# A change to a kernel

A Trainium2 kernel in raw Bass. Each change is traced through the code before it is run; then its result is given, and at the end why.

## The inputs

From the reference program:

~~~python
D_MODEL = 2048
BATCH = 1
SEQ = 256
DEPTH = 1
DEC_BATCH = 8
DEC_SEQ = 8
PAST_LEN = 256
PAGE_SIZE = 128
F32 = jnp.float32
N_META = 16
RMS_EPS = 1e-6
M_H = 4
M_DK = 128
M_DV = 256
M_CHUNK = 64
F_BIAS_INIT = 3.0
A_H = 8
A_DH = 128
IDX_H = 16
IDX_D = 64
TOPK_MAX = 256
Q_BLOCK = 128
REL_BUCKETS = 32
REL_MAX_DIST = 128
PEER_H = 8
PEER_DQ = 256
N_KEYS = 128
N_EXPERTS = N_KEYS * N_KEYS
PEER_TOPK = 16
PEER_BLOCK = 128
IN_SPLITS = (M_H * M_DK, M_H * M_DK, M_H * M_DV, M_H * M_DV, M_H, M_H,
             A_H * A_DH, A_H * A_DH, A_H * A_DH, IDX_H * IDX_D, IDX_D, IDX_H)
P_IN = sum(IN_SPLITS)
MIX = M_H * M_DV + A_H * A_DH
kernel_name = 'mlstm_dsa_peer_hybrid_step'
_drawn_inputs = setup_inputs
def setup_inputs(seed: int = 0) -> dict:
    key = jax.random.key(seed)
    ks = jax.random.split(key, 24)
    n_pages = PAST_LEN // PAGE_SIZE
    n_used = DEC_BATCH * n_pages
    n_pool = n_used + max(1, n_used // 4)
    def nrm(k, shape, s):
        return jax.random.normal(k, shape, F32) * s
    page_table = jax.random.permutation(ks[8], n_pool)[:n_used].reshape(DEC_BATCH, n_pages).astype(jnp.int32)
    return {
        'x_prompt': nrm(ks[0], (BATCH, SEQ, D_MODEL), 1.0),
        'x_sample': nrm(ks[1], (DEC_BATCH, DEC_SEQ, D_MODEL), 1.0),
        'cache_k': nrm(ks[2], (DEPTH, n_pool, PAGE_SIZE, A_H, A_DH), 1.0),
        'cache_v': nrm(ks[3], (DEPTH, n_pool, PAGE_SIZE, A_H, A_DH), 1.0),
        'cache_kidx': nrm(ks[4], (DEPTH, n_pool, PAGE_SIZE, IDX_D), 1.0),
        'state_C': nrm(ks[5], (DEPTH, DEC_BATCH, M_H, M_DK, M_DV), 0.1),
        'state_n': nrm(ks[6], (DEPTH, DEC_BATCH, M_H, M_DK), 0.1),
        'state_m': nrm(ks[7], (DEPTH, DEC_BATCH, M_H), 1.0),
        'page_table': page_table,
        'meta_tokens': nrm(ks[9], (N_META, D_MODEL), 1.0),
        'rel_bias': nrm(ks[10], (REL_BUCKETS, A_H), 0.5),
        'final_norm_g': 1.0 + nrm(ks[11], (D_MODEL,), 0.02),
        'norm1_g': 1.0 + nrm(ks[12], (DEPTH, D_MODEL), 0.02),
        'w_in': nrm(ks[13], (DEPTH, D_MODEL, P_IN), D_MODEL ** -0.5),
        'b_i': nrm(ks[14], (DEPTH, M_H), 0.1),
        'b_f': F_BIAS_INIT + nrm(ks[15], (DEPTH, M_H), 0.1),
        'mh_norm_g': 1.0 + nrm(ks[16], (DEPTH, M_H * M_DV), 0.02),
        'w_out': nrm(ks[17], (DEPTH, MIX, D_MODEL), MIX ** -0.5),
        'norm2_g': 1.0 + nrm(ks[18], (DEPTH, D_MODEL), 0.02),
        'peer_wq': nrm(ks[19], (DEPTH, D_MODEL, PEER_H * PEER_DQ), D_MODEL ** -0.5),
        'peer_k1': nrm(ks[20], (DEPTH, PEER_H, N_KEYS, PEER_DQ // 2), (PEER_DQ // 2) ** -0.5),
        'peer_k2': nrm(ks[21], (DEPTH, PEER_H, N_KEYS, PEER_DQ // 2), (PEER_DQ // 2) ** -0.5),
        'peer_u': nrm(ks[22], (DEPTH, N_EXPERTS, D_MODEL), D_MODEL ** -0.5),
        'peer_v': nrm(ks[23], (DEPTH, N_EXPERTS, D_MODEL), PEER_H ** -0.5),
    }
def setup_inputs(seed=0):
    import zlib
    import numpy as np
    out = dict(_drawn_inputs(seed))
    spreads = {}
    factors = {'final_norm_g': 8.423, 'b_f': 8.0, 'mh_norm_g': 3.107, 'norm2_g': 3.274}
    for name, (base, spread) in spreads.items():
        noise = np.random.default_rng([zlib.crc32(name.encode()), seed]).standard_normal(out[name].shape)
        drawn = base * np.exp(spread * noise) if base else spread * noise
        out[name] = __import__('jax').numpy.asarray(drawn.astype(out[name].dtype))
    for name, factor in factors.items():
        out[name] = (out[name] * factor).astype(out[name].dtype)
    return out
~~~

## The kernel

This version passes the check below. Parts that the changes do not touch are left out, as marked.

~~~python
from contextlib import ExitStack
import numpy as np
import concourse.bass as bass
from concourse import mybir
ALU = mybir.AluOpType
ACT = mybir.ActivationFunctionType
F32 = mybir.dt.float32
I32 = mybir.dt.int32
U32 = mybir.dt.uint32
FR = mybir.dt.float32r
AX_X = mybir.AxisListType.X
P = 128
D = 2048
KC = D // P
META, SEQ, SB, ST = 16, 256, 8, 8
TP = META + SEQ
TS = SB * ST
# ... lines 18 to 21 left out
IH, ID = 16, 64
# ... lines 23 to 25 left out
KS = PAST + ST
QW = AH * ST // 2
QG = AH // 2 * (QW + ST)
NK = 128
PH, PK = 8, 16
BUCKETS = 32
# ... lines 32 to 42 left out
NO_META = {*range(J_MQ, J_MQ + 4), *range(J_MO, J_MO + 8), *range(J_AQ, J_AQ + 8), *range(J_IQ, J_IQ + 8)}
NAT = [(0, 128), (128, 128), (256, 16), (TP, TS)]
XTILES = [(0, 128), (128, 128), (256, 80)]
NTILES = [(0, 128), (128, 128), (256, 64)]
# ... lines 47 to 52 stand in the diff
POINTS_B = 2 * KC + 3 + 4 + 2 * KC + 1 + 8
LD = 256
SMALL_LOADS = 11
SM_W = (128, 80)
SM = 208
def bucket_of(rel):
    rel = np.maximum(rel, 0)
    half = BUCKETS // 2
    nf = np.maximum(rel, 1).astype(np.float32)
    scale = np.float32(np.log(128 / half))
    large = half + (np.log(nf / np.float32(half)).astype(np.float32) / scale * np.float32(BUCKETS - half)).astype(np.int32)
    return np.where(rel < half, rel, np.minimum(large, BUCKETS - 1))
# ... lines 65 to 88 left out
    at, packed, col = {}, [], 0
    for name, a in out.items():
        at[name] = (col, a.shape)
# ... lines 92 to 94 left out
def plan_jobs():
    jobs = []
    for i in range(3):
        jobs += [("x", i, q) for q in range(KC // 4)]
    early = [(key, n % 8) for n, key in enumerate(jobs)] + [(("gcols",), 4), (("bias", 0), 5), (("bias", 1), 6)] + [(("bt", h), 4 + h % 4) for h in range(AH)]
    early += [(("wcol",), 4)] + [(("ix", *divmod(k, IH)), 4 + (k + 1) % 4) for k in range(2 * IH)]
    jobs = [("natki",)]
    jobs += [("nat", i, q) for i in range(4) for q in range(7)]
    jobs += [("cols",), ("n0",), ("bs",)]
    for h in range(MH):
        jobs += [("mR", h)] + [("mS", h, j) for j in range(3)]
        jobs += [("sR", h), ("sW", h), ("sS", h)]
        jobs += [("mN", h, 0), ("mN", h, 1), ("mC", h), ("sN", h), ("mT", h, 0), ("mT", h, 1)]
        for b in range(SB):
            jobs += [("sC", h, b)]
        jobs += [("sT", h)]
    jobs += [("nout",)]
    for i in range(2):
        jobs += [("wrep",)] if i else []
        for h in range(AH + 3):
            jobs += [("aL", i, h)] if h < AH else []
            jobs += [("sI", h)] if h < SB and i else []
            jobs += [("aP", i, h - 2)] if 2 <= h < AH + 2 else []
            jobs += [("sScore",)] if h == AH and i else []
            jobs += [("aO", i, h - 3)] if h >= 3 else []
    jobs = early + [(key, n % 8) for n, key in enumerate(jobs)]
    lane = 0
    for q in range(SB + 2):
        for key, at_ in (("sL", q), ("sP", q - 1)):
            if 0 <= at_ < SB:
                jobs.append(((key, at_), lane % 6))
                lane += 1
    jobs.append((("sQ",), lane % 6))
    jobs += [(("sO",), 6), (("sT2",), 5)]
    query_jobs = lambda t: [(("qt", t, 0), 0), (("qt", t, 1), 1), (("pS", t, 0), 2), (("qt", t, 2), 3), (("pS", t, 1), 0),
# ... lines 130 to 137 stand in the diff
    for n, (key, b) in enumerate(jobs):
        order[key], home[key], turn[key] = n, b, used[b]
        used[b] += 1
    return order, home, turn
def build(nc, a, o, consts, const_at):
# ... lines 143 to 145 left out
    def at(name, offset, shape, dt=F32):
        return nc.alloc_sbuf_tensor_at(name, shape, dt, offset=base + offset, align_bytes=4)
# ... lines 148 to 150 left out
    ROUNDS = [PH * PK, PH * PK, PH * PK // 2]
    FIRST = [0, PH * PK, 2 * PH * PK]
    TOTAL = sum(ROUNDS)
    COLS = [P, P, TS]
    def tile_of(r):
        t = 0 if r < FIRST[1] else 1 if r < FIRST[2] else 2
# ... lines 157 to 175 stand in the diff
                k, f = row % KC, row // KC
                if r < NW:
                    full_read(sp, 2 * KC - 1)
                else:
                    last = r - NW
# ... lines 181 to 203 stand in the diff
            sp.dma_start(h1[2][TS * n:TS * n + TS, :], xs).then_inc(S["xr_in"], 16)
        broadcast(gf, a["final_norm_g"], "gf_in")
        weight_rows(a["w_out"][0], 2)
        weight_rows(a["peer_wq"][0], 3)
# ... lines 208 to 210 left out
        for d in range(4):
            part = slice(512 * d, 512 * d + 512)
            sp.wait_ge(S["y_done"], 3 + d)
            out(ys[:, part], h1[2][0:TS, part])
    def tail_tensor(pe, open_bank, close, flip):
        def add_rows(r):
            t, j = tile_of(r)
            w = COLS[t]
            if j == 0:
                if t == 0:
                    banks_idle(pe, ("pS", 0, 3), range(4, 8))
                elif t == 1:
                    banks_idle(pe, ("pS", 2, 3), range(4))
                elif t == 2:
# ... lines 225 to 228 left out
            pe.wait_ge(row_in[r % NG], 16 * (r // NG + 1))
            for d in range(4):
                mm = pe.matmul(accs[t][d][0:w, :], diag[r % ND][:, 0:w], rows_in[r % NG][:, D + 512 * d:D + 512 * d + 512],
# ... lines 232 to 239 left out
        def query(t, q, what):
            b = open_bank((what, t, q))
            evacuated(pe, (("wq" if what == "qt" else "qt"), t, q))
            for n in range(4):
                part = slice((4 * q + n) * P, (4 * q + n + 1) * P)
                if what == "qt":
                    mm = flip(b[:, n * P:(n + 1) * P], qqn[t][:, part], P)
# ... lines 247 to 296 stand in the diff
                for k in range(KC):
                    r = 2 * KC * (part - 2) + KC * f + k
                    pe.wait_ge(wk_in[r % NW], 16 * (r // NW + 1))
                    for n in range(2):
                        for d in range(2):
                            mm = pe.matmul(outs[n][d][:], lhs[n][:, k, :], wk[r % NW][:, 512 * d:512 * d + 512], start=(k == 0), stop=(k == KC - 1))
                            if k == KC - 1:
                                close(mm)
                    if k < KC - 1:
                        mm.then_inc(S["wk_used"], 1)
                    beside()
        def project(g, beside):
# ... lines 309 to 311 left out
            product(2 * g, (mixB, mix2), beside)
            for _ in range(3):
                beside()
            for t in tiles:
                for q in range(4):
                    b = open_bank(("xt", t, q))
                    pe.wait_ge(S["x2n_done"], 4 * t + q + 1)
                    for n in range(4):
                        mm = flip(b[:, n * P:(n + 1) * P], x2n[t][:, (4 * q + n) * P:(4 * q + n + 1) * P], P)
                    close(mm)
# ... lines 322 to 330 stand in the diff
            beside()
            for t in tiles:
                for q, what in ((0, "qt"), (1, "qt"), (0, "pS"), (2, "qt"), (1, "pS"), (3, "qt"), (2, "pS"), (3, "pS")):
                    query(t, q, what)
                    if what == "pS":
                        beside()
        project(0, lambda: None)
        point, done = [0], [0]
        def beside():
            point[0] += 1
            while done[0] < rounds_by(point[0]) - 1:
                add_rows(done[0])
                done[0] += 1
        project(1, beside)
        while done[0] < TOTAL:
# ... lines 346 to 358 stand in the diff
            nc.scalar.activation(gate[t][:, h, :], gate[t][:, h, :], ACT.Exp, accum_out=gsum[t][:, h:h + 1]).then_inc(S["gate_exp"], 1)
        def row_squares(t):
            w = COLS[t]
            act.wait_ge(S["acc_done"], FIRST[t] + ROUNDS[t])
# ... lines 363 to 377 left out
        def evacuate(key, dst):
            b = take(act, key)
            give(nc.scalar.copy(dst, b[:] if len(dst.shape) == 2 else b[:].rearrange("p (n w) -> p n w", n=4)), key)
        def project(g, beside):
            tiles = ((0,), (1, 2))[g]
            def squares_of(t, d):
                evacuated(act, ("wo", t, d))
                part = slice(512 * d, 512 * d + 512)
                return nc.scalar.activation(x2n[t][:, part], h1[t][:, part], ACT.Square, accum_out=nst[t][:, d:d + 1])
            if g == 0:
                for n in range(3, KC):
                    weight_high(act, n)
# ... lines 390 to 392 left out
                for n in range(KC, KC + 2):
                    weight_high(act, n)
# ... lines 395 to 397 left out
            else:
                for f in range(2):
                    for _ in range(KC):
                        beside()
# ... lines 402 to 405 left out
            beside()
# ... lines 407 to 410 left out
            beside()
            beside()
            for t in tiles:
                for q in range(4):
                    if g:
                        evacuate(("xt", t, q), x2T[t][:, 4 * q:4 * q + 4, :])
                    else:
                        b = take(act, ("xt", 0, q))
                        nc.scalar.copy(lh[:, 4 * q:4 * q + 4, :], b[:].rearrange("p (n w) -> p n w", n=4)).then_inc(S["lhs_hi"], 1)
# ... lines 420 to 433 stand in the diff
                    for _ in range(KC):
                        beside()
                    if f == 0:
                        act.wait_ge(S["e_done"], PH)
                    for t in tiles:
                        for d in range(2 * f, 2 * f + 2):
                            evacuate(("wq", t, d), qqn[t][:, 512 * d:512 * d + 512])
            beside()
            for t in tiles:
                for q, what in ((0, "qt"), (1, "qt"), (0, "pS"), (2, "qt"), (1, "pS"), (3, "qt"), (2, "pS"), (3, "pS")):
                    evacuate((what, t, q), (x2T if what == "qt" else sc)[t][:, 4 * q:4 * q + 4, :])
                    if what == "pS":
                        beside()
# ... lines 447 to 449 left out
        gate_at = {HSTEPS * h - 1: (0, h) for h in range(1, PH)}
        for t in (1, 2):
            gate_at.update({POINTS_B + HSTEPS * (PH * (t - 1) + h) + 5: (t, h) for h in range(PH)})
        def beside():
            point[0] += 1
            while done[0] < min(rounds_by(point[0]), TOTAL):
                one_gelu(done[0])
                done[0] += 1
            if point[0] in gate_at:
                exp_gate(*gate_at[point[0]])
        project(1, beside)
        while done[0] < TOTAL:
            beside()
        nc.scalar.activation(nst[0][:, 6:7], ident[:, 0:1], ACT.Sqrt)
# ... lines 464 to 470 stand in the diff
            ids = expert2 if t == 2 else expert[t]
            for j in range(ROUNDS[t]):
# ... lines 473 to 478 stand in the diff
                                             in_offset=bass.IndirectOffsetOnAxis(ap=ids[:, j:j + 1], axis=0)).then_inc(row_in[r % NG], 16)
    def tail_vector(dve, link):
        rows3 = lambda v: v.rearrange("p (k a) -> p k a", a=1).to_broadcast([P, PK, PK])
        cols3 = lambda v: v.rearrange("p (a k) -> p a k", a=1).to_broadcast([P, PK, PK])
        def top_pair(tops, places, src):
            link(nc.vector.max(tops[:, 0:8], src))
            link(nc.vector.max_index(places[:, 0:8], tops[:, 0:8], src))
        def next_pair(tops, places, src):
            link(nc.vector.match_replace(src, tops[:, 0:8], src, GONE))
            link(nc.vector.max(tops[:, 8:16], src))
            link(nc.vector.max_index(places[:, 8:16], tops[:, 8:16], src))
        def key_of(n):
            link(nc.vector.tensor_tensor(equal[:], rows3(placef[:, n, :]), cols3(iota[:, 0:PK]), ALU.is_equal))
            link(nc.vector.tensor_tensor(equal[:], equal[:], cols3(bestf[:, n, :]), ALU.mult))
            link(nc.vector.tensor_reduce(slot[:, n, :], equal[:], AX_X, ALU.add))
        def head_step(t, h, u):
            if u < 2:
                if h % 2 == 0 and u == 0:
                    evacuated(dve, ("pS", t, h // 2))
                top_pair(best[:, u, :], besti[:, u, :], sc[t][:, 2 * h + u, :])
                next_pair(best[:, u, :], besti[:, u, :], sc[t][:, 2 * h + u, :])
            elif u == 2:
                link(nc.vector.tensor_tensor(cand[:].rearrange("p (k j) -> p k j", k=PK), rows3(best[:, 0, :]), cols3(best[:, 1, :]), ALU.add))
                link(nc.vector.tensor_copy(bestf[:], besti[:]))
                top_pair(sums, pair, cand[:])
            elif u == 3:
                next_pair(sums, pair, cand[:])
                nc.vector.tensor_tensor(gate[t][:, h, :], sums[:], sums[:, 0:1].to_broadcast([P, PK]), ALU.subtract).then_inc(S["best_done"], 1)
                link(nc.vector.tensor_scalar(place[:, 0, :], pair[:], 4, None, ALU.logical_shift_right))
                link(nc.vector.tensor_scalar(place[:, 1, :], pair[:], 15, None, ALU.bitwise_and))
                link(nc.vector.tensor_copy(placef[:], place[:]))
            elif u == 4:
                key_of(0)
# ... lines 512 to 520 stand in the diff
            for n in range(2):
                half = slice(TS * n, TS * n + TS)
                link(nc.vector.tensor_copy(gate2[half, :], flat[half, half]))
                ins = nc.vector.tensor_copy(expert2[half, :], expert[2][half, half])
            ins.then_inc(S["c_rows"], 1)
        def diagonal(r):
            t, j = tile_of(r)
            weight = gate[t][:].rearrange("p h k -> p (h k)") if t < 2 else gate2[:]
            src = ident if t < 2 else ident2[:]
# ... lines 530 to 532 left out
            nc.vector.tensor_scalar(diag[r % ND][:, 0:COLS[t]], src, dots[t % 2][:, j:j + 1], weight[:, j:j + 1], ALU.mult, ALU.mult).then_inc(S["diag_done"], 1)
        def row_mean(t):
# ... lines 535 to 537 left out
            nc.vector.tensor_scalar(ssq[0:w, 0:1], yst[0:w, 0:1], 1.0 / D, EPS, ALU.mult, ALU.add).then_inc(S["sums_ms"], 1)
        def row_out(t):
            w = COLS[t]
            dve.wait_ge(S["sums_rms"], t + 1)
            link(nc.vector.reciprocal(yst[0:w, 1:2], ssq[0:w, 0:1]))
            dve.wait_ge(S["gf_in"], 16)
            for d in range(4):
                part = slice(512 * d, 512 * d + 512)
                ins = nc.vector.scalar_tensor_tensor(h1[t][0:w, part], accs[t][d][0:w, :], yst[0:w, 1:2], gf[0:w, part], ALU.mult, ALU.mult)
                if t == 2 or d == 3:
                    ins.then_inc(S["y_done"], 1)
        def one_dot(r):
            t, j = tile_of(r)
            dve.wait_ge(row_in[r % NG], 16 * (r // NG + 1))
            u = rows_in[r % NG][:, 0:D]
            nc.vector.tensor_tensor_reduce(u, u, x2n[t][:], 1.0, 0.0, ALU.mult, ALU.add, dots[t % 2][:, j:j + 1]).then_inc(S["dot_done"], 1)
# ... lines 554 to 559 left out
        def project(g, beside):
            tiles = ((0,), (1, 2))[g]
            def add_input(t, d):
                part = slice(512 * d, 512 * d + 512)
                b = take(dve, ("wo", t, d))
                give(nc.vector.tensor_tensor(h1[t][:, part], h1[t][:, part], b[:], ALU.add), ("wo", t, d))
# ... lines 566 to 577 left out
            else:
                for f in range(2):
                    for _ in range(KC):
                        beside()
# ... lines 582 to 584 left out
            beside()
            dve.wait_ge(S["norm_sq"], g + 1)
            for t in tiles:
                link(nc.vector.tensor_reduce(nst[t][:, 5:6], nst[t][:, 0:4], AX_X, ALU.add))
                ins = nc.vector.tensor_scalar(nst[t][:, 4:5], nst[t][:, 5:6], 1.0 / D, EPS, ALU.mult, ALU.add)
            ins.then_inc(S["norm_ms"], 1)
            beside()
            dve.wait_ge(S["norm_rms"], g + 1)
            dve.wait_ge(S["g2_in"], 16)
            for t in tiles:
                link(nc.vector.reciprocal(nst[t][:, 5:6], nst[t][:, 4:5]))
                for q in range(4):
                    part = slice(512 * q, 512 * q + 512)
                    nc.vector.scalar_tensor_tensor(x2n[t][:, part], h1[t][:, part], nst[t][:, 5:6], g2[:, part], ALU.mult, ALU.mult).then_inc(S["x2n_done"], 1)
            if g == 0:
                for q in range(4):
                    b = take(dve, ("xt", 0, q))
                    dve.wait_ge(S["lhs_hi"], q + 2)
                    give(nc.vector.tensor_tensor(ll[:, 4 * q:4 * q + 4, :], b[:].rearrange("p (n w) -> p n w", n=4),
                                                 lh[:, 4 * q:4 * q + 4, :].bitcast(F32), ALU.subtract), ("xt", 0, q))
# ... lines 605 to 610 stand in the diff
        def samples_twice():
            evacuated(dve, ("sT2",))
            link(nc.vector.tensor_tensor(ident2[:], ident[:, 0:TS], ident[:, TS:P], ALU.add))
            for n in range(2):
                ins = nc.vector.tensor_copy(mix2[:, :, TS * n:TS * n + TS], mixC[:])
# ... lines 616 to 623 stand in the diff
            point[0] += 1
            last = min(rounds_by(point[0]), TOTAL)
            step = True
            while done[0] < last or step:
                r, done[0] = done[0], min(done[0] + 1, last)
                if r < last:
                    one_dot(r)
                if done[0] == last:
                    if left:
                        head_step(*left.pop(0))
                    step = False
                if r < last:
                    diagonal(r)
                    row_work(r)
        project(1, beside)
        for t in (1, 2):
            left += [(t, h, u) for h in range(PH) for u in range(HSTEPS)]
            while left:
                beside()
            if t == 2:
                halves()
        while done[0] < TOTAL:
            beside()
        row_mean(2)
        row_out(2)
    with ctx:
# ... lines 650 to 658 left out
        xnat = at("xnat", PR, [P, 3, D])
        WR = PR + NJ * CH
# ... lines 661 to 668 left out
        g1 = at("g1", 8192, [P, D])
        squares = at("squares", 16384, [P, D])
        grow = at("grow", 6016, [56, P])
        xnh = at("xnh", NR + 512, [P, KC, T], FR)
        xnl = at("xnl", WR + 33024, [P, KC, T], FR)
        wh = [at(f"wh{s}", NR + 22016 + 8192 * s, [P, KC, P], FR) for s in range(2)]
        wl = [at(f"wl{s}", WR + s * 16384, [P, KC, LD], FR) for s in range(2)]
# ... lines 676 to 743 left out
        kT = [at(f"kT{s}", o_, [P, AH, KS]) for s, o_ in enumerate((NR, 113408))]
        pz = at("pz", 92672, [P, 2, AH, 2 * TS - ST])
        vpage = [at(f"vpage{s}", o_, [P, 2, AH * DH]) for s, o_ in enumerate((PR, PR + 8192, SI))]
# ... lines 747 to 754 left out
        logitS = [at(f"logitS{s}", AV + 2304 + s * 1056, [AH * ST, KS]) for s in range(2)]
        stS = at("stS", AV + 4416, [AH * ST, 4])
        outS = at("outS", 8192, [P, AH * DH // 2])
        h1 = [at(f"h1_{n}", 8192 + 8192 * n, [P, D]) for n in range(3)]
# ... lines 759 to 769 stand in the diff
        pair = at("pair", TK + 64, [P, PK], U32)
        best = at("best", TK + 128, [P, 2, PK])
        besti = at("besti", TK + 256, [P, 2, PK], U32)
        bestf = at("bestf", TK + 384, [P, 2, PK])
        place = at("place", TK + 512, [P, 2, PK], U32)
# ... lines 775 to 778 left out
        gsum = [at(f"gsum{n}", TK + 2944 + 32 * n, [P, PH]) for n in range(3)]
# ... lines 780 to 783 left out
        gf = at("gf", WR + 33024, [P, D])
        mix2 = at("mix2", 128512, [P, KC, P])
        x2n = [at(f"x2n{n}", 154368 + 8192 * n, [P, D]) for n in range(3)]
        x2T = [at(f"x2T{n}", o_, [P, KC, P]) for n, o_ in enumerate((178944, WR + 33024 + 8192, 128512))]
        qqn = [at(f"qqn{n}", o_, [P, D]) for n, o_ in enumerate((187136, 178944, 187136))]
        sc = [at(f"sc{n}", o_, [P, 2 * PH, NK]) for n, o_ in enumerate((187136, 178944, 187136))]
        kT12 = at("kT12", 195328, [P, 2 * PH, NK])
        g2 = at("g2", 203520, [P, D])
        expert = [at(f"expert{n}", 2048 + 512 * n, [P, PH * PK], I32) for n in range(3)]
        gate = [at(f"gate{n}", 3584 + 512 * n, [P, PH, PK]) for n in range(3)]
        dots = [at(f"dots{n}", 5120 + 512 * n, [P, PH * PK]) for n in range(2)]
        expert2 = at("expert2", small, [P, PH * PK // 2], I32)
        gate2 = at("gate2", small + 256, [P, PH * PK // 2])
        bank = [ctx.enter_context(nc.psum_tensor(f"bank{i}", [P, 512], F32)) for i in range(8)]
        accs = [bank[4:8], bank[0:4], bank[4:8]]
        rb_dram = nc.dram_tensor("rb_dram", (AH, RW), F32).ap()
        bank_free = [sem(f"bank_free{i}") for i in range(8)]
        mm_ready = sem("mm_ready")
        S = {n: sem(n) for n in (
# ... lines 803 to 810 left out
            "best_done", "gate_exp", "e_done", "wk_used", "wk_hi", "wk_lo", "lhs_hi", "lhs_lo", "xr_in", "g2_in", "keys_in", "norm_sq", "norm_ms", "norm_rms",
# ... lines 812 to 814 left out
        row_in = [sem(f"row_in{n}") for n in range(NG)]
        wk_in = [sem(f"wk_in{n}") for n in range(NW)]
        wf_in = [sem(f"wf_in{n}") for n in range(NF)]
        def take(eng, key):
            eng.wait_ge(mm_ready, JOB[key] + 1)
            return bank[HOME[key]]
        def give(ins, key):
            return ins.then_inc(bank_free[HOME[key]], 1)
        def evacuated(eng, key):
            eng.wait_ge(bank_free[HOME[key]], TURN[key] + 1)
        def banks_idle(eng, key, which=range(8)):
            for b in which:
                n = sum(1 for k in JOB if HOME[k] == b and JOB[k] <= JOB[key])
                if n > 0:
                    eng.wait_ge(bank_free[b], n)
# ... lines 830 to 841 left out
        def _(sp):
            def out(dst, src):
                outs_sent[0] += 1
                sp.dma_start(dst, src).then_inc(S["out_sent"], 16)
            def load_block(b):
                if b >= 2:
                    sp.wait_ge(S["proj_mm"], 2 * (b - 1))
                if b == 0:
                    dst, src = wring[0][:, :, 0:SM], a["w_small"].rearrange("(k p) n -> p k n", p=P)
                else:
                    j = SLOTS[2 * (b - 1)]
                    col = C_MQ + P * j if j < J_AQ else C_AQ + P * (j - J_AQ)
                    dst, src = wring[b % 2][:], a["w_in"][0].rearrange("(k p) n -> p k n", p=P)[:, :, col:col + LD]
                sp.dma_start(dst, src).then_inc(S[f"w_in{b % 2}"], 16)
# ... lines 856 to 860 left out
            sp.dma_start(g1[:], bass.AP(tensor=g.tensor, offset=g.offset, ap=[[0, P], [1, D]])).then_inc(S["g1_in"], 16)
# ... lines 862 to 885 left out
            src = bass.AP(tensor=rb_dram.tensor, offset=rb_dram.offset, ap=[[1, P], [RW, AH], [1, BTW]])
            sp.dma_start(bt_raw[:], src).then_inc(S["bt_in"], 16)
            for h in range(AH):
                src = bass.AP(tensor=rb_dram.tensor, offset=rb_dram.offset + RW * h + 8, ap=[[1, ST], [1, KS]])
                sp.dma_start(bs_raw[ST * h:ST * h + ST], src).then_inc(S["bt_in"], 16)
# ... lines 891 to 905 left out
            for i, (_, w_) in enumerate(NAT):
                sp.dma_start(rows_out("kidx", i), nki[0:w_, i, :]).then_inc(S["ki_sent"], 16)
            for i, (_, w_) in enumerate(NAT):
# ... lines 909 to 971 left out
        def _(pe):
# ... lines 973 to 976 left out
            def close(mm):
                mm.then_inc(mm_ready, 1)
# ... lines 979 to 1002 left out
            for i, (_, w) in enumerate(XTILES):
# ... lines 1004 to 1038 left out
            for i, (c, w) in enumerate(NAT):
                mm = flip(b[0:w, ID * i:ID * i + ID], ikT[0:ID, c:c + w], ID)
            close(mm)
            for i, (c, w) in enumerate(NAT):
                for q, j in enumerate((J_MV, J_MV + 4, J_AV, J_AV + 4, J_AK, J_AK + 4, J_MK)):
# ... lines 1044 to 1047 left out
            b = open_bank(("cols",))
            pe.wait_ge(S["rows_done"], 1)
            pe.wait_ge(S["rows_exp"], 1)
            for j, (c, w) in enumerate(NAT):
                mm = flip(b[0:w, MH * j:MH * j + MH], crow[:, c:c + w], MH)
            for j, (c, w) in enumerate(NTILES):
# ... lines 1054 to 1190 left out
        def _(act):
            steps = [0]
            def link(ins):
                steps[0] += 1
                ins.then_inc(S["act_step"], 1)
                act.wait_ge(S["act_step"], steps[0])
# ... lines 1197 to 1202 left out
            def token_high(i):
                c, w = XTILES[i]
                for q in range(4):
                    b = take(act, ("x", i, q))
                    nc.scalar.copy(xnh[:, 4 * q:4 * q + 4, c:c + w], b[:, 0:4 * w].rearrange("p (n w) -> p n w", n=4)).then_inc(S["xnh_done"], 1)
            def high(n):
# ... lines 1209 to 1213 left out
                nc.scalar.copy(wh[n % 2][:, :, 0:w], wring[b % 2][:, :, P * (n % 2):P * (n % 2) + w]).then_inc(S["w_hi"], 1)
            def tile_out(n):
                act.wait_ge(S["proj_mm"], n + 1)
                t0 = tile_tokens(n)
                if n == 0:
                    ins = nc.scalar.copy(ikT[:], bank[0][:, 0:T])
                elif n == 1:
                    ins = nc.scalar.mul(iwT[:], bank[1][64:64 + IH, 0:T], scale_i)
                else:
                    ins = nc.scalar.copy(projT[:, SLOTS[n - 2], t0:T], bank[n % 4][:, t0:T])
# ... lines 1224 to 1238 left out
            for n in range(TILES + 2):
# ... lines 1240 to 1250 left out
                elif n == 9:
# ... lines 1252 to 1254 left out
                elif n == 38:
# ... lines 1256 to 1259 left out
            for i, (_, w) in enumerate(NAT):
                ins = nc.scalar.copy(nki[0:w, i, :], b[0:w, ID * i:ID * i + ID])
            give(ins, ("natki",))
            for i, (_, w) in enumerate(NAT):
                for q in (2, 3, 4, 5):
# ... lines 1265 to 1268 left out
                    give(nc.scalar.copy(dst, b[0:w, :]), ("nat", i, q))
# ... lines 1270 to 1280 left out
            for i in range(2):
                for h in range(AH + 3):
# ... lines 1283 to 1293 left out
                    if 2 <= h < AH + 2:
                        k = i * AH + h - 2
                        b = take(act, ("aP", i, h - 2))
                        nc.scalar.copy(probT[k % 2][:, 0:2, :], b[:, 0:2 * P].rearrange("p (n w) -> p n w", n=2))
                        give(nc.scalar.copy(probT[k % 2][0:META, 2, :], b[0:META, 2 * P:3 * P]), ("aP", i, h - 2))
                    if h >= 3:
                        b = take(act, ("aO", i, h - 3))
                        give(nc.scalar.copy(mix[i][:, AH + h - 3, :], b[:, 0:P]), ("aO", i, h - 3))
            act.wait_ge(S["pz_zero"], 1)
            act.wait_ge(S["m_sent"], 32)
            nc.scalar.copy(lh[:], mixA[:]).then_inc(S["lhs_hi"], 1)
            for q in range(SB + 1):
# ... lines 1306 to 1309 left out
                if q:
# ... lines 1311 to 1314 left out
                    give(nc.scalar.copy(pz[:, 0:2, :, TS - ST:TS], b[:, 0:2 * AH * ST].rearrange("p (n h t) -> p n h t", n=2, h=AH)), ("sP", n))
            for n in range(2):
                weight_high(act, n)
            b = take(act, ("sO",))
            give(nc.scalar.copy(outS[:], b[:]), ("sO",))
            weight_high(act, 2)
            b = take(act, ("sT2",))
            give(nc.scalar.copy(mixC[:, AH:2 * AH, :], b[:].rearrange("p (h t) -> p h t", h=AH)), ("sT2",))
            tail_scalar(act, link)
        @block.gpsimd
        def _(pool):
# ... lines 1326 to 1334 left out
            for n in range(2):
                rows_ = slice(ID * n, ID * n + ID)
                for c in range(IH // 2):
                    ins = nc.gpsimd.tensor_copy(iqz[rows_, :, (2 * c + n) * ST:(2 * c + n + 1) * ST],
                                                projT[rows_, J_IQ + c, TP:T].rearrange("p (b t) -> p b t", t=ST))
# ... lines 1340 to 1360 left out
        def _(dve):
            steps = [0]
            def link(ins):
                steps[0] += 1
                ins.then_inc(S["vec_step"], 1)
                dve.wait_ge(S["vec_step"], steps[0])
            def row_scale(i):
# ... lines 1368 to 1370 left out
                nc.vector.tensor_scalar(r, r, 1.0 / D, EPS, ALU.mult, ALU.add).then_inc(S["mean_done"], 1)
                dve.wait_ge(S["rms_done"], i + 1)
                link(nc.vector.reciprocal(s, r))
                dve.wait_ge(S["g1_in"], 16)
                nc.vector.scalar_tensor_tensor(xnat[0:w, i, :], xnat[0:w, i, :], s, g1[0:w, :], ALU.mult, ALU.mult).then_inc(S["xn_done"], 1)
            def token_low(i):
                c, w = XTILES[i]
                for q in range(4):
                    b = take(dve, ("x", i, q))
                    dve.wait_ge(S["xnh_done"], 4 * i + q + 1)
                    give(nc.vector.tensor_tensor(xnl[:, 4 * q:4 * q + 4, c:c + w], b[:, 0:4 * w].rearrange("p (n w) -> p n w", n=4),
                                                 xnh[:, 4 * q:4 * q + 4, c:c + w].bitcast(F32), ALU.subtract), ("x", i, q))
            def low(n):
                w = tile_width(n)
                dve.wait_ge(S["w_hi"], n + 1)
                part = slice(P * (n % 2), P * (n % 2) + w)
                ring = n // 2 % 2
                nc.vector.tensor_tensor(wl[ring][:, :, part], wring[ring][:, :, part], wh[n % 2][:, :, 0:w].bitcast(F32), ALU.subtract).then_inc(S["w_lo"], 1)
# ... lines 1389 to 1487 left out
            def head_output(b, rows_, cells, e, turn, key, ht, squares_):
# ... lines 1489 to 1496 left out
                nc.vector.tensor_scalar(s2, s2, 1.0 / DV, EPS, ALU.mult, ALU.add).then_inc(S["ssq"], 1)
                dve.wait_ge(S["rms"], turn)
                link(nc.vector.reciprocal(s0, s2))
                nc.vector.tensor_scalar(ht[0:rows_, :], ht[0:rows_, :], s0, None, ALU.mult).then_inc(S["hn"], 1)
# ... lines 1501 to 1572 left out
            for i in range(2):
# ... lines 1574 to 1580 left out
                for h in range(AH + 1):
# ... lines 1582 to 1590 left out
                    if h:
# ... lines 1592 to 1594 left out
                        nc.vector.tensor_scalar(logit[k % 3][:], logit[k % 3][:], st[:, 4 + k % 2:5 + k % 2], None, ALU.mult).then_inc(S["prob_done"], 1)
# ... lines 1596 to 1609 left out
            for q in range(SB + 1):
                if q == 2:
                    dve.wait_ge(S["lhs_hi"], 1)
                    nc.vector.tensor_tensor(ll[:], mixA[:], lh[:].bitcast(F32), ALU.subtract).then_inc(S["lhs_lo"], 1)
# ... lines 1614 to 1620 left out
                if q:
# ... lines 1622 to 1625 left out
                    nc.vector.tensor_scalar(logitS[n % 2][:, 0:PAST], logitS[n % 2][:, 0:PAST], top8S[:, n % 2:n % 2 + 1], None, ALU.mult).then_inc(S["probS_done"], 1)
# ... lines 1627 to 1643 left out
def kernel(**inputs):
# ... lines 1645 to 1663 left out
    a["w_small"] = nc.dram_tensor("in_w_small", small.shape, F32, kind="ExternalInput").ap()
# ... lines 1665 to 1680 left out
~~~

## The check

Each version is built for the chip and then run in the instruction-level simulator with its race detector on. The run must end, and the outputs must be finite and agree with the reference within bounds. A version can fail by a data race, a semaphore race, a deadlock, NaN or inf, wrong values, a read of memory that it has not written, or a refusal by the build. The simulator fills memory that was never written with NaN and refuses most reads of bytes that still belong to an earlier tile.

## Change 1, to the kernel above

~~~diff
--- before.py
+++ after.py
@@ -47,6 +47,8 @@
 BTW = 400
 RW = 528
 NG, ND, NW, NF, NH = 4, 4, 6, 6, 4
+KU = 4
+FEW = KC + 8
 NQ = 3
 HD = 1024
 HSTEPS = 6
@@ -130,8 +132,8 @@
                             (("qt", t, 3), 1), (("pS", t, 2), 2), (("pS", t, 3), 3)]
     pair_jobs = lambda key: [((key, t, 2 * f + d), 2 * (t - 1) + d) for f in range(2) for t in (1, 2) for d in range(2)]
     jobs += [(("wo", 0, d), d) for d in range(4)] + [(("xt", 0, q), 4 + q) for q in range(4)]
-    jobs += [(("wq", 0, 0), 0), (("wq", 0, 1), 1), (("qt", 0, 0), 4), (("pS", 0, 0), 6), (("qt", 0, 1), 5), (("wq", 0, 2), 2), (("wq", 0, 3), 3),
-             (("pS", 0, 1), 7), (("qt", 0, 2), 0), (("qt", 0, 3), 1), (("pS", 0, 2), 2), (("pS", 0, 3), 3)]
+    for d, (qt_, ps_) in enumerate(((4, 6), (5, 7), (0, 2), (1, 3))):
+        jobs += [(("wq", 0, d), d), (("qt", 0, d), qt_), (("pS", 0, d), ps_)]
     jobs += pair_jobs("wo") + [(("xt", t, q), q) for t in (1, 2) for q in range(4)]
     jobs += pair_jobs("wq") + query_jobs(1) + query_jobs(2)
     order, home, turn, used = {}, {}, {}, [0] * 8
@@ -157,19 +159,37 @@
         return t, r - FIRST[t]
     def rounds_by(point):
         return min(point, POINTS_B) * 3 // 2 + max(0, point - POINTS_B)
+    def slot_of(n):
+        return n % NF if n < FEW else n % (NF // 2)
+    def high_slot(n):
+        return n % NH if n < KC else n % (NH - 1)
+    def slot_use(n):
+        return sum(1 for k in range(n) if slot_of(k) == slot_of(n))
     def full_read(eng, n):
-        part, k = n // KC, n % KC
-        if k == KC - 1:
-            take(eng, (("wo", "wq")[part], 0, 3))
+        if n == KC - 1:
+            take(eng, ("wo", 0, 3))
+        elif n < KC:
+            eng.wait_ge(S["wk_used"], n + 1)
+        elif n % KU == KU - 1:
+            take(eng, ("wq", 0, (n - KC) // KU))
         else:
-            eng.wait_ge(S["wk_used"], (KC - 1) * part + k + 1)
+            eng.wait_ge(S["wk_used"], KC - 1 + (n - KC) // KU * (KU - 1) + n % KU + 1)
+    FULL_USED = KC - 1 + KC // KU * (KU - 1)
     def tail_sync(sp, out):
-        def full_rows(w, part, rows_=range(KC)):
-            for k in rows_:
-                n = KC * part + k
-                if n >= NF:
-                    full_read(sp, n - NF)
-                sp.dma_start(wf[n % NF][:], w[P * k:P * k + P, :]).then_inc(wf_in[n % NF], 16)
+        def slot_ready(n):
+            before = [k for k in range(n) if slot_of(k) == slot_of(n)]
+            if before:
+                full_read(sp, before[-1])
+        def full_rows(rows_):
+            for n in rows_:
+                slot_ready(n)
+                sp.dma_start(wf[slot_of(n)][:], a["w_out"][0][P * n:P * n + P, :]).then_inc(wf_in[slot_of(n)], 16)
+        def column_blocks():
+            for n in range(KC, 2 * KC):
+                d, k = (n - KC) // KU, (n - KC) % KU
+                slot_ready(n)
+                src = a["peer_wq"][0][KU * P * k:KU * P * (k + 1), 512 * d:512 * d + 512].rearrange("(k p) c -> p k c", p=P)
+                sp.dma_start(wf[slot_of(n)][:].rearrange("p (k c) -> p k c", k=KU), src).then_inc(wf_in[slot_of(n)], 16)
         def weight_rows(w, part):
             for row in range(2 * KC):
                 r = 2 * KC * (part - 2) + row
@@ -181,23 +201,22 @@
                     if last % KC == KC - 1:
                         take(sp, (("wo", "wq")[last // (2 * KC)], 2, 2 * (last // KC % 2) + 1))
                     else:
-                        sp.wait_ge(S["wk_used"], 2 * (KC - 1) + last - last // KC + 1)
+                        sp.wait_ge(S["wk_used"], FULL_USED + last - last // KC + 1)
                 sp.dma_start(wk[r % NW][:], w[P * k:P * k + P, HD * f:HD * f + HD]).then_inc(wk_in[r % NW], 16)
         def broadcast(dst, src, done):
             sp.dma_start(dst[:], bass.AP(tensor=src.tensor, offset=src.offset, ap=[[0, P], [1, D]])).then_inc(S[done], 16)
         sp.wait_ge(S["iqz_done"], 1)
-        full_rows(a["w_out"][0], 0, range(3))
+        full_rows(range(3))
         xp, xs = a["x_prompt"][0], a["x_sample"].rearrange("b t d -> (b t) d")
         yp, ys = o["y_prompt"][0], o["y_sample"].rearrange("b t d -> (b t) d")
         take(sp, ("sP", SB - 1))
-        full_rows(a["w_out"][0], 0, range(3, KC // 2))
+        full_rows(range(3, KC // 2))
         evacuated(sp, ("sT2",))
         sp.dma_start(h1[0][:], xp[0:P]).then_inc(S["xr_in"], 16)
-        full_rows(a["w_out"][0], 0, range(KC // 2, KC))
+        full_rows(range(KC // 2, KC))
         broadcast(g2, a["norm2_g"][0], "g2_in")
-        full_rows(a["peer_wq"][0], 1, range(KC // 2))
         sp.dma_start(kT12[:], a["keys"].rearrange("d (n k) -> d n k", n=2 * PH)).then_inc(S["keys_in"], 16)
-        full_rows(a["peer_wq"][0], 1, range(KC // 2, KC))
+        column_blocks()
         take(sp, ("wq", 0, 3))
         sp.dma_start(h1[1][:], xp[P:2 * P]).then_inc(S["xr_in"], 16)
         for n in range(2):
@@ -247,50 +266,63 @@
                 else:
                     mm = pe.matmul(b[:, n * P:(n + 1) * P], x2T[t][:, 4 * q + n, :], kT12[:, 4 * q + n, :], start=True, stop=True)
             close(mm)
-        def first_query(k):
-            if k == KC - 4:
-                query(0, 0, "qt")
-            elif k == KC - 3:
-                pe.wait_ge(S["keys_in"], 16)
-                query(0, 0, "pS")
-            elif k == KC - 2:
-                query(0, 1, "qt")
+        def first_queries(outs):
+            def unit(n):
+                d, first = (n - KC) // KU, (n - KC) % KU * KU
+                pe.wait_ge(S["wk_lo"], n + 1)
+                for i in range(KU):
+                    k = first + i
+                    if d == 0:
+                        evacuated(pe, ("xt", 0, k // 4))
+                    cols = slice(512 * i, 512 * i + 512)
+                    pe.matmul(outs[d][:], lh[:, k, :], wfh[high_slot(n)][:, cols], start=(k == 0), stop=False)
+                    pe.matmul(outs[d][:], ll[:, k, :], wfh[high_slot(n)][:, cols], start=False, stop=False)
+                    mm = pe.matmul(outs[d][:], lh[:, k, :], wfl[slot_of(n)][:, cols], start=False, stop=(k == KC - 1))
+                if k == KC - 1:
+                    close(mm)
+                else:
+                    mm.then_inc(S["wk_used"], 1)
+            for d in range(4):
+                n = KC + KU * d
+                unit(n)
+                if d:
+                    query(0, d - 1, "qt")
+                unit(n + 1)
+                if d == 1:
+                    pe.wait_ge(S["keys_in"], 16)
+                if d:
+                    query(0, d - 1, "pS")
+                for k in range(2, KU):
+                    unit(n + k)
+            query(0, 3, "qt")
+            query(0, 3, "pS")
         def product(part, lhs, beside):
             key = ("wo", "wq")[part % 2]
             if part < 2:
                 outs = [open_bank((key, 0, d)) for d in range(4)]
-                if part == 0:
-                    pe.wait_ge(S["lhs_lo"], 1)
+                if part:
+                    first_queries(outs)
+                    return
+                pe.wait_ge(S["lhs_lo"], 1)
                 def cell(k, d):
-                    n = KC * part + k
-                    pe.wait_ge(S["wk_lo"], n + 1)
+                    pe.wait_ge(S["wk_lo"], k + 1)
                     cols = slice(512 * d, 512 * d + 512)
-                    pe.matmul(outs[d][:], lh[:, k, :], wfh[n % NH][:, cols], start=(k == 0), stop=False)
-                    pe.matmul(outs[d][:], ll[:, k, :], wfh[n % NH][:, cols], start=False, stop=False)
-                    mm = pe.matmul(outs[d][:], lh[:, k, :], wfl[n % NF][:, cols], start=False, stop=(k == KC - 1))
+                    pe.matmul(outs[d][:], lh[:, k, :], wfh[high_slot(k)][:, cols], start=(k == 0), stop=False)
+                    pe.matmul(outs[d][:], ll[:, k, :], wfh[high_slot(k)][:, cols], start=False, stop=False)
+                    mm = pe.matmul(outs[d][:], lh[:, k, :], wfl[slot_of(k)][:, cols], start=False, stop=(k == KC - 1))
                     if k == KC - 1:
                         close(mm)
                     elif d == 3:
                         mm.then_inc(S["wk_used"], 1)
                 for k in range(KC - 4):
-                    if part and k % 4 == 0:
-                        evacuated(pe, ("xt", 0, k // 4))
                     for d in range(4):
                         cell(k, d)
-                    if k == 0 and part == 0:
+                    if k == 0:
                         sample_turn()
-                if part:
-                    evacuated(pe, ("xt", 0, 3))
-                for d in range(2):
-                    for k in range(KC - 4, KC - 1):
-                        cell(k, d)
-                for d in range(2):
-                    cell(KC - 1, d)
-                for k in range(KC - 4, KC):
-                    for d in (2, 3):
-                        cell(k, d)
-                    if part and k < KC - 1:
-                        beside(k)
+                for half in ((0, 1), (2, 3)):
+                    for k in range(KC - 4, KC):
+                        for d in half:
+                            cell(k, d)
                 return
             for f in range(2):
                 outs = [[open_bank((key, t, 2 * f + d)) for d in range(2)] for t in (1, 2)]
@@ -322,9 +354,7 @@
                     if q % 2:
                         beside()
             if g == 0:
-                product(1, (), first_query)
-                for q, what in ((1, "pS"), (2, "qt"), (3, "qt"), (2, "pS"), (3, "pS")):
-                    query(0, q, what)
+                product(1, (), beside)
                 return
             evacuated(pe, ("xt", tiles[-1], 3))
             product(2 * g + 1, [x2T[t] for t in tiles], beside)
@@ -346,13 +376,14 @@
             add_rows(done[0])
             done[0] += 1
     def weight_high(act, n):
-        act.wait_ge(wf_in[n % NF], 16 * (n // NF + 1))
-        if n >= NH:
-            full_read(act, n - NH)
-        nc.scalar.copy(wfh[n % NH][:], wf[n % NF][:]).then_inc(S["wk_hi"], 1)
+        act.wait_ge(wf_in[slot_of(n)], 16 * (slot_use(n) + 1))
+        earlier = [k for k in range(n) if high_slot(k) == high_slot(n)]
+        if earlier:
+            full_read(act, earlier[-1])
+        nc.scalar.copy(wfh[high_slot(n)][:], wf[slot_of(n)][:]).then_inc(S["wk_hi"], 1)
     def weight_low(dve, n):
         dve.wait_ge(S["wk_hi"], n + 1)
-        nc.vector.tensor_tensor(wfl[n % NF][:], wf[n % NF][:], wfh[n % NH][:].bitcast(F32), ALU.subtract).then_inc(S["wk_lo"], 1)
+        nc.vector.tensor_tensor(wfl[slot_of(n)][:], wf[slot_of(n)][:], wfh[high_slot(n)][:].bitcast(F32), ALU.subtract).then_inc(S["wk_lo"], 1)
     def tail_scalar(act, link):
         def exp_gate(t, h):
             act.wait_ge(S["best_done"], PH * t + h + 1)
@@ -420,14 +451,19 @@
                     if q % 2:
                         beside()
             if g == 0:
-                for n in range(KC + 2, 2 * KC):
+                for n in range(KC + 2, KC + 6):
                     weight_high(act, n)
-                for q, what in ((0, "wq"), (1, "wq"), (0, "qt"), (0, "pS"), (1, "qt"), (2, "wq"), (3, "wq"),
-                                (1, "pS"), (2, "qt"), (3, "qt"), (2, "pS"), (3, "pS")):
-                    if what == "wq":
-                        evacuate((what, 0, q), qqn[0][:, 512 * q:512 * q + 512])
-                    else:
-                        evacuate((what, 0, q), (x2T if what == "qt" else sc)[0][:, 4 * q:4 * q + 4, :])
+                for d in range(4):
+                    evacuate(("wq", 0, d), qqn[0][:, 512 * d:512 * d + 512])
+                    later = range(KC + KU * d + 6, min(KC + KU * d + 10, 2 * KC))
+                    for n in later[0:1]:
+                        weight_high(act, n)
+                    evacuate(("qt", 0, d), x2T[0][:, 4 * d:4 * d + 4, :])
+                    for n in later[1:2]:
+                        weight_high(act, n)
+                    evacuate(("pS", 0, d), sc[0][:, 4 * d:4 * d + 4, :])
+                    for n in later[2:]:
+                        weight_high(act, n)
                 return
             else:
                 for f in range(2):
@@ -464,7 +500,6 @@
         row_squares(2)
         row_root(2)
     def tail_pool(pool):
-        take(pool, ("wq", 0, 3))
         for t in range(3):
             if t == 2:
                 pool.wait_ge(S["c_rows"], 1)
@@ -473,6 +508,8 @@
                 r = FIRST[t] + j
                 if t < 2 and j % PK == 0:
                     pool.wait_ge(S["e_done"], PH * t + j // PK + 1)
+                if r == NG // 2:
+                    full_read(pool, FEW - 1)
                 if r >= NG:
                     pool.wait_ge(S["acc_done"], r - NG + 1)
                 nc.gpsimd.indirect_dma_start(out=rows_in[r % NG][:], out_offset=None, in_=UV_DR,
@@ -512,9 +549,12 @@
             else:
                 key_of(1)
                 nc.vector.scalar_tensor_tensor(expert[t][:, PK * h:PK * h + PK], slot[:, 0, :], float(NK), slot[:, 1, :], ALU.mult, ALU.add).then_inc(S["e_done"], 1)
-                dve.wait_ge(S["gate_exp"], PH * t + h + 1)
-                link(nc.vector.reciprocal(gsum[t][:, h:h + 1], gsum[t][:, h:h + 1]))
-                link(nc.vector.tensor_scalar(gate[t][:, h, :], gate[t][:, h, :], gsum[t][:, h:h + 1], None, ALU.mult))
+                if t or h:
+                    gate_share(t, h)
+        def gate_share(t, h):
+            dve.wait_ge(S["gate_exp"], PH * t + h + 1)
+            link(nc.vector.reciprocal(gsum[t][:, h:h + 1], gsum[t][:, h:h + 1]))
+            link(nc.vector.tensor_scalar(gate[t][:, h, :], gate[t][:, h, :], gsum[t][:, h:h + 1], None, ALU.mult))
         def halves():
             dve.wait_ge(S["e_done"], PH * 3)
             flat = gate[2][:].rearrange("p h k -> p (h k)")
@@ -605,6 +645,8 @@
                     weight_low(dve, KC + 1 + q)
                 for n in range(KC + 5, 2 * KC):
                     weight_low(dve, n)
+                    for u in range(HSTEPS)[2 * (n - KC - 7):2 * (n - KC - 6)] if n >= KC + 7 else ():
+                        head_step(0, 0, u)
             beside()
             for _ in range(2 * len(tiles) + 2 * KC + 1 + 4 * len(tiles)):
                 beside()
@@ -616,8 +658,7 @@
             ins.then_inc(S["mix_dup"], 1)
         project(0, lambda: None)
         dve.wait_ge(S["x2n_done"], 4)
-        for u in range(HSTEPS):
-            head_step(0, 0, u)
+        gate_share(0, 0)
         point, done = [0], [0]
         left = [(0, h, u) for h in range(1, PH) for u in range(HSTEPS)]
         def beside():
@@ -759,11 +800,11 @@
         rows_in = [at(f"rows_in{n}", 32768 + 16384 * n, [P, 2 * D]) for n in range(NG)]
         diag = [at(f"diag{n}", 98304 + 512 * n, [P, P]) for n in range(ND)]
         wk = [at(f"wk{n}", 100352 + 4096 * n, [P, HD]) for n in range(NW)]
-        full_at = [100352 + 8192 * n for n in range(3)] + [62464 + 8192 * n for n in range(3)]
+        full_at = [100352 + 8192 * n for n in range(3)] + [65536 + 8192 * n for n in range(3)]
         wf = [at(f"wf{n}", o_, [P, D]) for n, o_ in enumerate(full_at)]
         wfl = [at(f"wfl{n}", o_, [P, D], FR) for n, o_ in enumerate(full_at)]
-        wfh = [at(f"wfh{n}", o_, [P, D], FR) for n, o_ in enumerate((46080, 54272, 29696, 37888))]
-        lh = at("lh", 16640, [P, KC, P], FR)
+        wfh = [at(f"wfh{n}", o_, [P, D], FR) for n, o_ in enumerate((24576, 162560, 137984, 32768))]
+        lh = at("lh", 16384, [P, KC, P], FR)
         ll = at("ll", 176384, [P, KC, P], FR)
         TK = 124928
         sums = at("sums", TK, [P, PK])
~~~

### Trace

1. The diff in order:
- Constants: `KU = 4` and `FEW = KC + 8` = 24 are new.
- `plan_jobs`: tile 0 jobs become wq d, qt d, pS d, with banks (4,6), (5,7), (0,2), (1,3).
- `slot_of`, `high_slot`, `slot_use`, `full_read` and `FULL_USED` set the wf/wfh rings and the `wk_used` counts.
- `tail_sync`: `column_blocks` loads `peer_wq` as 512-column blocks, and the keys load moves ahead of it.
- `weight_rows`: the offset becomes `FULL_USED`.
- Tensor: `first_queries` replaces `first_query`, so part 1 runs column block by column block over `lh`, `ll`, `wfh`, `wfl`.
- Scalar: evacuations of wq/qt/pS interleave with `weight_high`.
- Pool: the wait on wq 0,3 is replaced by `full_read(pool, FEW - 1)` at r = 2.
- Vector: `head_step(0, 0, u)` moves between `weight_low` calls, and `gate_share` is split off.
- Addresses: wf 3..5, wfh 0..3 and `lh` move. `ll`, `x2T`, `qqn` and `sc` keep theirs.

2. Job order. The planned order is wq0, qt0, pS0, wq1, qt1, and so on. `first_queries` closes wq0 at unit 19. Then at d = 1 come unit 20, qt0, unit 21, pS0, unit 22 and unit 23 (closes wq1). At the end come wq3, qt3, pS3. The `mm_ready` order agrees with `JOB`. Bank 0 goes wq0 then qt2, and bank 4 goes xt0 then qt0. The body of `open_bank` is left out.

3. `wk_used`. Part 0 gives 15 increments. Part 1 gives three per group of four, 12 in all, so `FULL_USED` = 27. `full_read(20)` waits 15 + 3 + 0 + 1 = 19, and unit 20 is indeed the 19th increment. `full_read(23)` is `take(("wq",0,1))`, which unit 23 closes. The counts hold.

4. Rings. Slots for n = 16..23 are 4,5,0,1,2,3,4,5, and for n = 24..31 they are 0,1,2,0,1,2,0,1. Load 24 waits on read 18, and load 27 waits on read 24. `slot_use(24)` counts 0,6,12,18 = 4, so the wait is 80, and the fifth load of slot 0 brings 80. High slots: n = 16 uses slot 1 after 13, 17 uses slot 2 after 14, and 18 uses slot 0 after 12. Each wait names the last user.

5. Could this hang? The Scalar engine runs `weight_high` to n = 21 before `evacuate(("wq",0,0))`. n = 21 needs read 18, which the Tensor engine reaches without any evacuation of wq. Unit 20 needs `wk_lo` 21, also available. qt0 needs wq0 evacuated, which follows n = 21. The Vector engine's first head step sits after `weight_low(23)` and needs pS0. The Scalar engine evacuates pS0 after `weight_high(23)`? `later` for d = 0 is 22..25: n = 22 goes before qt0, 23 before pS0, and 24, 25 after. n = 23 (slot 2) needs read 20, which precedes qt0. No cycle shows.

6. Column blocks. Block (d, k) brings rows 512k..512k+511, and the view `(k p) c -> p k c` puts row block i at columns 512i. `unit` uses `first + i` with `cols` 512i. This matches, and the bytes are 4*512*4 = 8192, the slot size. On the SBUF side partitions remain in dim 0.

7. Pool. r = 0 writes `rows_in[0]` at 32768..49152, which covers wfh[3] (32768..40960). wfh[3] is used only for n < 16 (3, 7, 11, 15), and `e_done` 1 comes after `weight_low(25)`, long behind part 0. `rows_in[1]` at 49152..65536 meets no wf. Gathers r = 2, 3 cover wf[3..5] (65536..90112), last used by n = 21, 22, 23. `full_read(pool, 23)` precedes r = 2. That closes.

8. `lh` at 16384..24576 is h1[1]'s space, and h1[1] is loaded only after `take(sp, ("wq",0,3))`, when every `lh` read has ended. wfh[0] at 24576 is h1[2]'s space. The load lies behind the same take. wfh[1] at 162560 is x2n[1]'s space, written in the second `project`. Earlier tenants of 137984 and 162560 are partly in left-out lines, so nothing is claimed there.

9. `qqn[0]` and `sc[0]` share 187136. pS0 writes 187136..189184, the part of qqn that qt0 has already read (pS0 needs qt0 evacuated). wq1's evacuation writes 189184 onward. Each block is disjoint or ordered.

10. `x2T[0]` against `ll`. `ll = at("ll", 176384, [P, KC, P], FR)` covers 176384..184576, and block k starts at 176384 + 512k. `x2T[0]` is at 178944..187136. They overlap over 178944..184576, which is `ll` blocks 5..15. In the old order all of d = 0, 1 was done before qt0, and only k = 12..15 of `ll` (from 182528) was still needed, while qt0 wrote 178944..180992. Then qt1 wrote 180992..183040 with only block 15 (184064) left. Those were disjoint.

11. Does the new order keep this? In `first_queries`, d = 1 issues unit 20, then `query(0, 0, "qt")`, then `unit(21)`. Unit 21 has first = 4 and reads `ll[:, 4..7, :]` = 178432..180480. The Scalar engine, on qt0's close, runs `evacuate(("qt", 0, 0), x2T[0][:, 0:4, :])`, writing 178944..180992. Bytes 178944..180480 are common.

12. Is there a wait that orders them? The Scalar engine before that copy waits for `mm_ready` at qt0, for wq0, and in `weight_high(22)` (high slot 1, earlier user 19) for `take(("wq",0,0))`. None covers unit 21. The Tensor engine waits in unit 21 only on `wk_lo` 22, and `evacuated(pe, ("xt",0,k//4))` appears only when d == 0. The wait for qt0's evacuation comes in pS0, after unit 21. Nothing orders the copy and the reads, and the Trainium skill's overview says engines run independently unless a semaphore stands between them.

13. Later consequence. Unit 22 reads `ll` blocks 8..11 from 180480, of which block 8 is by then overwritten (ordered through pS0). d = 2 and d = 3 read blocks 5..8 again as transposed queries. Values would also be wrong: `ll` should hold a small residue and holds whole query values instead, finite.

14. Ranking. Semaphore counts, rings and gather guards hold. The overlap of `x2T[0]` with `ll` is certain on every schedule. The first meeting is the unordered pair of the Scalar copy of qt0 and unit 21's matmuls, which a race detector should report before any output is compared. Wrong values are the consequence behind it. The forecast is a data race.

Verdict before the run: it fails with a data race (chance of passing: 3 in 100).

### Result

The version read memory that it had not written, or went out of bounds.

~~~text
RuntimeError: Attempt to read data for sbuf tensor ll_188 (id: 145) accessed memory that's potentially conflicting with
  - x2T0_213 (line 149, 
~~~

## Trying a fix

Steps 10 to 12 found this fault: the message's `ll_188` is `ll`, and its `x2T0_213` is `x2T[0]`, whose 178944..187136 overlaps `ll` up to 184576. The message is cut after "line 149". Transposed queries need bytes whose `ll` blocks are already finished.

~~~diff
--- before.py
+++ after.py
@@ -826,5 +826,5 @@
         mix2 = at("mix2", 128512, [P, KC, P])
         x2n = [at(f"x2n{n}", 154368 + 8192 * n, [P, D]) for n in range(3)]
-        x2T = [at(f"x2T{n}", o_, [P, KC, P]) for n, o_ in enumerate((178944, WR + 33024 + 8192, 128512))]
+        x2T = [at(f"x2T{n}", o_, [P, KC, P]) for n, o_ in enumerate((170752, WR + 33024 + 8192, 128512))]
         qqn = [at(f"qqn{n}", o_, [P, D]) for n, o_ in enumerate((187136, 178944, 187136))]
         sc = [at(f"sc{n}", o_, [P, 2 * PH, NK]) for n, o_ in enumerate((187136, 178944, 187136))]
~~~

At 170752..178944, `x2T[0]` takes the later `x2n[2]` bytes, beyond `wfh[1]`. `qt0` and `qt1` end at 174848, below `ll`. `qt2` reaches only `ll` block 0, finished by unit 28; `qt3` follows unit 31. Tensor order and `mm_ready` cover both. `x2n[2]` is first written in `project(1)`, after `pS3`. An unseen tenant of 170752..176384, or a hidden later fault, is the main risk; a pass is likely. Chance of passing: 80 in 100.

The patched version passed the check.

The pass confirms that moving `x2T[0]` to 170752 is enough, and no unseen tenant of 170752..176384 stopped it; the patched version was not run on a chip. The patch cures the fault, adds no wait and gives up nothing of the change. `x2T[0]` still shares 176384..178944 with `ll` blocks 0..4, so issuing `qt2` before unit 28 could bring the fault back. Which earlier tensors lie at 170752..176384 stands partly in left-out lines, so on that point the text rests on the pass alone.

## Why change 1 failed

The stated check refuses most reads of bytes that still belong to an earlier tile, and an operand that is read again needs its bytes untouched until the last read. Before the change, order alone gave that: only blocks 13..15 were unread when qt0 was issued, and only block 15 when qt1 was. A chip would be harmed too (not run): the product would take query values in place of residues.

The trace in hindsight. Step 14 went wrong: "The first meeting is the unordered pair of the Scalar copy of qt0 and unit 21's matmuls, which a race detector should report". It assumed that the race report comes ahead of the check on stale bytes. The stated check also "refuses most reads of bytes that still belong to an earlier tile", and no step weighed that against the race.

Step 13 already had such a read. Block 8 is overwritten before unit 22 reads it, and that is ordered through pS0. This read is bad on every schedule; in the clash in unit 21 only which of the two comes first depends on timing. Step 13 filed it only as wrong values, although it is a read under one name of bytes written under another, which the stale-bytes check refuses.

The message as printed does not name the unit whose read was refused. Step 10 is off by one block for the old order: `first_query` issued qt0 after the k = 12 cells of d = 2, 3, so k = 12 was no longer needed; its conclusion that the ranges were disjoint stands. The unordered pair of step 12 is real. The patched version has neither fault.

To carry over. When a change reorders a product so that an operand is read again after another buffer is filled, compare the two byte ranges for every later read. Where a synchronized write under another name comes before such a read, expect the stale-bytes refusal, unless another fault is met first.
